# A change to a kernel

A Trainium2 kernel in raw Bass. Each change is traced through the code before it is run; then its result is given, and at the end why.

## The inputs

From the reference program:

~~~python
D_MODEL = 1024
BATCH = 1
SEQ = 512
DEPTH = 2
GRID_W = 64
Q_BLOCK = 128
RET_CHUNK = 128
NORM_EPS = 1e-6
DIFF_HEADS = 4
DIFF_HEAD_DIM = 64
DIFF_V_DIM = 2 * DIFF_HEAD_DIM
DIFF_WIDTH = DIFF_HEADS * DIFF_V_DIM
PARTIAL_ROT_DIM = DIFF_HEAD_DIM // 4
PARTIAL_ROPE_THETA = 500000.0
RET_HEADS = 4
RET_KEY_DIM = 128
RET_VAL_DIM = 128
RET_WIDTH = RET_HEADS * RET_VAL_DIM
RET_ROPE_THETA = 10000.0
GQA_Q_HEADS = 8
GQA_KV_HEADS = 2
GQA_GROUP = GQA_Q_HEADS // GQA_KV_HEADS
GQA_HEAD_DIM = 64
GQA_WIDTH = GQA_Q_HEADS * GQA_HEAD_DIM
AXIAL_DIM = GQA_HEAD_DIM // 2
AXIAL_ROPE_THETA = 10000.0
N_BRANCHES = 3
BRANCH_WIDTH = 512
D_FF = 4 * D_MODEL
IN_COLS = 7424
CTX_LEN = 256
D_MIX = D_MODEL
F_GROUPS = 4
F_GROUP_DIM = 64
F_WIDTH = F_GROUPS * F_GROUP_DIM
MLA_HEADS = 8
QK_NOPE_DIM = 64
QK_ROPE_DIM = 32
V_HEAD_DIM = 64
MLA_WIDTH = MLA_HEADS * V_HEAD_DIM
Q_LORA_RANK = 256
KV_LORA_RANK = 128
CONV_WIDTH = D_MIX - F_WIDTH - MLA_WIDTH
CONV_KERNEL = 31
N_MOD = 6
EPS = 1e-6
def setup_inputs(seed=0):
    out = dict(first_inputs(seed))
    for name, value in second_inputs(seed + 1).items():
        if name != "x":
            out[name + "_2"] = value
    return out
def setup_inputs(seed=0):
    import zlib
    import numpy as np
    out = dict(_drawn_inputs(seed))
    spreads = {}
    factors = {'diff_q_norm': 5.298,
     'diff_k_norm': 5.998,
     'diff_subln': 5.267,
     'ret_group_norm': 7.385,
     'gqa_q_norm': 8.0,
     'gqa_k_norm': 8.0,
     'ctx_2': 8.0,
     'c_ctx_2': 3.646,
     'b_mod_2': 5.203,
     'norm1_g_2': 8.0,
     'q_norm_g_2': 8.0,
     'w_uq_2': 3.764,
     'kv_norm_g_2': 8.0,
     'b_dw_2': 33.455,
     'conv_ln_g_2': 8.0,
     'conv_ln_b_2': 39.998,
     'norm2_g_2': 3.433}
    for name, (base, spread) in spreads.items():
        noise = np.random.default_rng([zlib.crc32(name.encode()), seed]).standard_normal(out[name].shape)
        drawn = base * np.exp(spread * noise) if base else spread * noise
        out[name] = __import__('jax').numpy.asarray(drawn.astype(out[name].dtype))
    for name, factor in factors.items():
        out[name] = (out[name] * factor).astype(out[name].dtype)
    return out
~~~

## The kernel

This version passes the check below. Parts that the changes do not touch are left out, as marked.

~~~python
import math
from contextlib import ExitStack
import numpy as np
import concourse.bass as bass
from concourse import mybir
F32 = mybir.dt.float32
F32R = mybir.dt.float32r
ACT = mybir.ActivationFunctionType
ALU = mybir.AluOpType
AX = mybir.AxisListType
P = 128
SEQ = 512
CTX = 256
ALL = SEQ + CTX
D = 1024
KT = D // P
DEPTH = 2
GRID_W = 64
NORM_EPS = 1e-6
# ... lines 20 to 26 left out
QUARTERS = 4
RAW = 4
# ... lines 29 to 31 left out
ROW = {}
# ... lines 33 to 38 left out
    ROW[_name] = _at
    _at += _rows
PARAM_ROWS = _at
MOD_COLS = 6 * KT
# ... lines 43 to 48 left out
class Step:
    def __init__(self, name, width=0, aux=None, branch=None, chunk=None, column=None, columns=None, d=None, dst=None,
                 gain=None, gate_reuse=None, h=None, hd=None, head=None, index=None, jt=None, kind=None, last=None,
                 layer=None, maps=None, n=None, norm=None, pair=None, part=None, qt=None, root=None, rope=None,
                 scale=None, score=None, slot=None, sq=None, t=None, table=None, tap=None, tile=None, tiles=None,
                 use=None, v=None, what=None):
        self.name, self.width = name, width
        self.aux, self.branch, self.chunk, self.column, self.columns, self.d = aux, branch, chunk, column, columns, d
        self.dst, self.gain, self.gate_reuse, self.h, self.hd, self.head = dst, gain, gate_reuse, h, hd, head
        self.index, self.jt, self.kind, self.last, self.layer, self.maps = index, jt, kind, last, layer, maps
        self.n, self.norm, self.pair, self.part, self.qt, self.root = n, norm, pair, part, qt, root
        self.rope, self.scale, self.score, self.slot, self.sq, self.t = rope, scale, score, slot, sq, t
        self.table, self.tap, self.tile, self.tiles, self.use, self.v = table, tap, tile, tiles, use, v
# ... lines 62 to 67 left out
def head_schedule(layer, num):
# ... lines 69 to 97 left out
    def finish(at, att, kind, h):
# ... lines 99 to 102 left out
        final = put(at + 3.6, "final", head=att)
# ... lines 104 to 108 left out
    for use in ("k", 0, "v", 1, 2, 3):
# ... lines 110 to 128 left out
        for dst, column, scale in (("q", RET_Q, 1.0), ("k", RET_K, P ** -0.5)):
# ... lines 130 to 184 left out
            s.head.chunk, s.head.tile = num["chunk"](), num["tile"]()
# ... lines 186 to 209 left out
            s.turn, s.tile = num["turn"](), last["value_tile"]
# ... lines 211 to 271 left out
            s.chunk, s.tile = num["chunk"](), num["tile"]()
# ... lines 273 to 288 left out
def mixer_schedule(last):
    width = SEQ if last else ALL
# ... lines 291 to 293 left out
    def chunk(use, column, slot=0):
# ... lines 295 to 321 left out
    def turned(h, i):
# ... lines 323 to 429 left out
            s.sq = s.norm.sq = num["sq"](s.norm.tiles)
# ... lines 431 to 438 left out
class Plan:
    def __init__(self):
        num = self.num = {k: Seq() for k in (
            "max head chunk tile rope sq value swish aux root normed rot turn decay unit pair w attend final_sq "
            "conv_in conv_done conv_normed ring y key_rope mla_rope mla_peak mla_column mla_row query_round key_round mla_turned mla_att mla_out mid "
            "rank_normed "
            "gqa mean split final gate norm norm_tile mlp_tile residual x_turn").split()}
        last = {"value_turn": -1, "swish_tile": -1, "final": -1}
        self.layers = []
        for layer in range(DEPTH):
# ... lines 449 to 454 left out
            s.mlp = self.linear(2 * KT * QUARTERS)
            s.mlp.tile_m = num["mlp_tile"](KT * QUARTERS)
            self.layers.append(s)
        self.param_aux = num["aux"]()
        self.first_chunks, self.first_tiles = num["chunk"].n, num["tile"].n
        mark, self.second = {}, []
        for layer in range(DEPTH):
            last_one = layer == DEPTH - 1
            s = Step("layer", layer=layer, last=last_one, width=SEQ if last_one else ALL)
# ... lines 464 to 468 left out
            s.norm2 = self.norm(KT, "mid", s.width)
            s.mlp = self.linear(2 * KT * QUARTERS)
            s.mlp.tile_m = num["mlp_tile"](KT * QUARTERS)
            self.second.append(s)
        self.final = self.norm(KT, "mid", SEQ)
# ... lines 474 to 480 stand in the diff
        n = self.num
        return Step("norm", tiles=tiles, width=width, sq=n["sq"](tiles), aux=n[bank](), root=n["root"](), v=n["split"](tiles),
                    chunk=n["chunk"].n, tile=n["tile"].n, norm=n["norm"]())
    def linear(self, tiles):
        n = self.num
        return Step("linear", tiles=tiles, chunk=n["chunk"](tiles), tile=n["tile"](tiles))
def constants():
# ... lines 488 to 492 left out
    def table(blocks):
        cos, sin = np.ones((P, SEQ)), np.zeros((P, SEQ))
        rot = np.zeros((P, P))
        for at, ang in blocks:
            n = ang.shape[1]
            for half in range(2):
                cos[at + half * n:at + (half + 1) * n] = np.cos(ang).T
# ... lines 500 to 519 left out
    for half in range(2):
# ... lines 521 to 528 left out
    second = {"mla_ropes": np.stack([mcos, msin]).astype(f), "mats2": np.stack([np.ones((P, P)), mrot]).astype(f),
              "dft_features": features.astype(f), "dft_positions": np.stack([np.cos(w), -np.sin(w)]).astype(f)}
    return {**second, "ropes": ropes, "mats": mats, "lag": x.astype(f), "halves_mask": mask.astype(f)}
def build(nc, a, out):
    plan = Plan()
    ctx = ExitStack()
    with ctx:
        def sb(name, shape, dt=F32, scope=ctx):
            return scope.enter_context(nc.sbuf_tensor(name, shape, dt))
        def sem(name):
            return ctx.enter_context(nc.semaphore(name))
# ... lines 540 to 544 left out
        ident = sb("ident", [P, P])
        par = sb("par", [P, P])
# ... lines 547 to 550 left out
        mod = sb("mod", [P, DEPTH, MOD_COLS, 2])
# ... lines 552 to 558 left out
        turn = ExitStack()
# ... lines 560 to 568 left out
        sq = sb("sq", [P, 2, SEQ], scope=one_scope)
        root = sb("root", [P, 2, SEQ], scope=one_scope)
# ... lines 571 to 591 left out
        turned = sb("turned", [P, 2, SEQ], scope=head_scope)
# ... lines 593 to 614 left out
        turn = ExitStack()
# ... lines 616 to 626 left out
        yhi = sb("yhi", [P, KT, ALL], F32R)
        ylo = sb("ylo", [P, KT, ALL], F32R)
        sb("end_of_cacc", [P, 2 * (CONV_OUT - ALL)])
        turn = ExitStack()
        sb("place_of_b7", [P, 4672], scope=turn)
        crow = sb("crow", [P, 2, D], scope=turn)
# ... lines 633 to 635 left out
        turn = ExitStack()
        vv = sb("vv", [P, 6, 512], scope=turn)
        wTx = sb("wTx", [P, 6, SEQ], scope=turn)
        wTc = sb("wTc", [P, 2, CTX], scope=turn)
        dft = sb("dft", [P, 2, 4, SEQ], scope=turn)
        outs = sb("outs", [P, 2, ALL], scope=turn)
# ... lines 642 to 647 stand in the diff
        sq2 = sb("sq2", [P, 2, ALL])
        turn = ExitStack()
        q2r = sb("q2r", [P, ALL], F32R, turn)
        k2r = sb("k2r", [P, ALL], F32R, turn)
        turn.close()
        vst2 = sb("vst2", [P, 2, ALL])
        root2 = sb("root2", [P, ALL])
        mats2 = sb("mats2", [P, 2, P])
# ... lines 656 to 659 left out
        hh = sb("hh", [P, KT, ALL])
# ... lines 661 to 663 left out
        wfour = sb("wfour", [P, 2, 2 * P])
        wpw = sb("wpw", [P, 2, 2 * P])
        cu = sb("cu", [P, 2, CONV_IN])
        q2 = sb("q2", [P, 3, ALL])
        k2 = sb("k2", [P, 2, ALL])
# ... lines 669 to 674 stand in the diff
        raw_in = [sem(f"raw_in{r}") for r in range(RAW)]
        w_hi, w_split, chunk_done = sem("w_hi"), sem("w_split"), sem("chunk_done")
        half_in = sem("half_in")
        param_in, const_in, out_done = sem("param_in"), sem("const_in"), sem("out_done")
        x_in = [sem(f"x_in{half}") for half in range(2)]
        mats_in = sem("mats_in")
        pool_const, x_turned, h_in, par_turned, par_ready = (
            sem("pool_const"), sem("x_turned"), sem("h_in"), sem("par_turned"), sem("par_ready"))
        small_sums, small_exp, small_done = sem("small_sums"), sem("small_exp"), sem("small_done")
        bank_evac = [sem(f"bank_evac{b}") for b in range(2)]
        aux_free = [sem(f"aux_free{b}") for b in range(2)]
        score_free = [sem(f"score_free{b}") for b in range(2)]
        turn_evac, att_free = sem("turn_evac"), sem("att_free")
        sq_ready, sq_used, rstd_ready, qn_ready = sem("sq_ready"), sem("sq_used"), sem("rstd_ready"), sem("qn_ready")
        rot_done, rope_done, turn_done, score_done = sem("rot_done"), sem("rope_done"), sem("turn_done"), sem("score_done")
        max_ready, weights_ready, attended = sem("max_ready"), sem("weights_ready"), sem("attended")
        swish_ready, decay_sum, decay_ready = sem("swish_ready"), sem("decay_sum"), sem("decay_ready")
        fsq_ready, fsq_used, mean_done, gqa_hi = sem("fsq_ready"), sem("fsq_used"), sem("mean_done"), sem("gqa_hi")
        v_ready, hi_ready, lo_ready = sem("v_ready"), sem("hi_ready"), sem("lo_ready")
        pe_passed = sem("pe_passed")
        m_square, m_relu = sem("m_square"), sem("m_relu")
# ... lines 696 to 702 stand in the diff
        mod_made, mod_kept, mod_turned = sem("mod_made"), sem("mod_kept"), sem("mod_turned")
        ring_done, mid_evac = sem("ring_done"), sem("mid_evac")
        y_hi, mla_rope, mla_log = sem("y_hi"), sem("mla_rope"), sem("mla_log")
        mla_column, mla_turned, mla_attended = sem("mla_column"), sem("mla_turned"), sem("mla_attended")
        mla_share, mla_scaled, mla_split = sem("mla_share"), sem("mla_scaled"), sem("mla_split")
        mla_att_free = sem("mla_att_free")
        query_round, key_round = sem("query_round"), sem("key_round")
        turned_free = [sem(f"turned_free{b}") for b in range(2)]
        second_const = sem("second_const")
        rank_normed, conv_zero, conv_sig, conv_in = (
            sem("rank_normed"), sem("conv_zero"), sem("conv_sig"), sem("conv_in"))
        conv_summed, conv_sq, conv_y, conv_gate, conv_out = (
            sem("conv_summed"), sem("conv_sq"), sem("conv_y"), sem("conv_gate"), sem("conv_out"))
        key_rope, context_turned, context_kept = sem("key_rope"), sem("context_turned"), sem("context_kept")
        context_squared, params_turned = sem("context_squared"), sem("params_turned")
        block = ctx.enter_context(nc.Block())
        def bank_wait(eng, sems, n):
            if n >= 2:
                eng.wait_ge(sems[n % 2], n // 2)
        def bank_done(eng, sems, n):
            eng.wait_ge(sems[n % 2], n // 2 + 1)
        def buffer_wait(eng, s, n, depth=2):
            if n >= depth:
                eng.wait_ge(s, n - depth + 1)
# ... lines 727 to 732 stand in the diff
            return [(0, SEQ, 0), (SEQ, ALL + 2, SEQ)]
        def tokens(out, width):
            if width == SEQ:
                return out.rearrange("p (b c) -> p b c", b=2)[:, :, 0:CTX]
            return out[:, 0:ALL]
        def pieces(width, first=0):
            return [(lo, min(lo + 512, width)) for lo in range(first, width, 512)]
        @block.sync
        def _(sp):
            for half in range(2):
                cols = slice(D // 2 * half, D // 2 * (half + 1))
                sp.dma_start(xrow[:, :, cols], a["x"][0][:, cols].rearrange("(t p) d -> p t d", p=P)).then_inc(x_in[half], 16)
            def rows(name, view, at=0, width=P):
                n = view.shape[0]
                sp.dma_start(prow[ROW[name]:ROW[name] + n, at:at + width], view).then_inc(param_in, 16)
# ... lines 748 to 761 left out
            for l in range(DEPTH):
                for i, name in enumerate(("ret_decay_fwd", "ret_decay_bwd")):
                    at = (2 * l + i) * RET_HEADS
                    sp.dma_start(drow[0:1, at:at + RET_HEADS], a[name][l:l + 1]).then_inc(param_in, 16)
                    n += 1
            assert n == PARAM_DMAS
            def slot(chunk):
                if chunk >= RAW:
                    sp.wait_ge(chunk_done, chunk - RAW + 1)
# ... lines 771 to 775 left out
            def second_constants():
                sp.dma_start(crow[:, :, :], a["ctx_2"][0].rearrange("(t p) d -> p t d", p=P)).then_inc(second_in, 16)
# ... lines 778 to 781 left out
                sp.dma_start(mats2[:, :, :], a["mats2"].rearrange("m p c -> p m c")).then_inc(second_in, 16)
                sp.dma_start(dft_features[:, :], a["dft_features"]).then_inc(second_in, 16)
# ... lines 784 to 826 left out
            for s in plan.layers:
                l = s.layer
                def half_chunk(chunk, dst, first, second):
# ... lines 830 to 834 left out
                    sp.wait_ge(half_in, 16 * halves)
                    sp.dma_start(view[1], second).then_inc(raw_in[r], 16)
# ... lines 837 to 866 left out
            first_in = [step for step in plan.second[0].mixer if step.name == "in"][:HI_AHEAD]
            for step in first_in:
                column_chunk(step.chunk, a["w_in_2"][0], step.column)
            for s in plan.second:
                l = s.layer
                if l:
                    before = plan.second[l - 1]
                    sp.wait_ge(chunk_done, before.out.chunk + 1)
# ... lines 875 to 880 left out
                for j in range(HI_AHEAD):
                    column_chunk(s.out.chunk + j, a["w_o_2"][l], P * j)
                sp.wait_ge(chunk_done, last_in + 1)
                for i in range(2):
                    sp.dma_start(dft[:, i], a["dft_positions"][i].rearrange("(k p) c -> p k c", p=P)).then_inc(dft_in, 16)
# ... lines 886 to 894 stand in the diff
            pool.memset(ident[:, :], 0.0).then_inc(pool_const, 1)
            pool.wait_ge(pool_const, 2)
            pool.affine_select(out=ident[:, :], in_=ident[:, :], compare_op=ALU.not_equal, fill=1.0, base=0,
                               pattern=[[-1, P]], channel_multiplier=1).then_inc(pool_const, 1)
            pool.wait_ge(pool_const, 3)
            pool.wait_ge(mod_turned, 2 * KT // RAW * QUARTERS * DEPTH)
# ... lines 901 to 904 left out
        def _(pe):
            def chunk_product(bank, slot, width, tile, x_hi, x_lo, ks, part=None, split=None, ready=None):
# ... lines 907 to 909 left out
                for i, k in enumerate(ks):
                    if part is not None and i not in part:
                        continue
                    if split is not None:
# ... lines 914 to 920 left out
            def pair_product(outs, chunks, x_hi, x_lo, width, split):
                parts = [[w[:, chunk % RAW].rearrange("p (k c) -> p k c", c=P) for w in (whi, wlo)] for chunk in chunks]
                for k in range(KT):
                    pe.wait_ge(lo_ready, split + k + 1)
                    for out, (whs, wls) in zip(outs, parts):
# ... lines 926 to 931 left out
                        if k == KT - 1:
                            last.then_inc(chunk_done, 1)
# ... lines 934 to 943 left out
            def first_sum(k):
                pe.wait_ge(sq_ready, k + 1)
                pe.matmul(ps[:, AUX, :], mats[:, 4, :], sq[:, k % 2], start=(k == 0), stop=(k == KT - 1)).then_inc(sq_used, 1)
# ... lines 947 to 995 left out
            for s in plan.layers:
                if s.layer:
                    norm(s.norm1)
                for step in s.heads:
# ... lines 1000 to 1034 left out
                    elif step.name == "score":
# ... lines 1036 to 1039 left out
                        for m in range(2):
                            rows = slice(64 * m, 64 * (m + 1))
# ... lines 1042 to 1056 left out
                    elif step.name == "attend":
# ... lines 1058 to 1064 left out
                        for t in range(4):
                            if step.kind == "gqa":
                                for m in range(2):
                                    rows = slice(64 * m, 64 * (m + 1))
# ... lines 1069 to 1148 left out
            def wide_chunk_product(out, slot, x_hi, x_lo, parts, ready=None, ks=range(KT)):
                whs = whi[:, slot].rearrange("p (k c) -> p k c", c=P)
                wls = wlo[:, slot].rearrange("p (k c) -> p k c", c=P)
                for k in ks:
                    if ready is not None and k in ready:
                        pe.wait_ge(*ready[k])
                    for lo, hi, at in parts:
                        pe.matmul(out[:, at:at + hi - lo], whs[:, k], x_hi[:, k, lo:hi], start=(k == 0), stop=False)
                    for lo, hi, at in parts:
                        pe.matmul(out[:, at:at + hi - lo], whs[:, k], x_lo[:, k, lo:hi], start=False, stop=False)
                    for lo, hi, at in parts:
                        last = pe.matmul(out[:, at:at + hi - lo], wls[:, k], x_hi[:, k, lo:hi], start=False,
                                         stop=(k == KT - 1))
                return last
            def plain_pieces(width):
                return [(lo, hi, lo) for lo, hi in pieces(width)]
            def wide_norm(n):
                pe.wait_ge(sq_used, n.sq + n.tiles)
                if n.aux:
                    pe.wait_ge(mid_evac, n.aux)
                for lo, hi in pieces(n.width):
                    total = root[:, n.root % 2] if n is plan.second[0].norm1 and lo == 0 else root2[:, lo:hi]
                    last = pe.matmul(mid[:, lo:hi], mats2[:, 0, :], total, start=True, stop=True)
                last.then_inc(norm_summed, 1)
            for s in plan.second:
# ... lines 1174 to 1176 left out
                for step in s.mixer:
# ... lines 1178 to 1203 left out
                    elif name == "fourier_features":
# ... lines 1205 to 1207 left out
                        for i in range(2):
                            tok = P * (2 * step.index + i)
# ... lines 1210 to 1242 left out
                    elif name == "values":
                        pe.wait_ge(rank_normed, s.marks["normed", "kv"])
                        bank_wait(pe, bank_evac, step.tile)
                        for i in range(2):
                            tok = P * (2 * step.index + i)
# ... lines 1248 to 1327 left out
                    elif name == "conv_mean":
# ... lines 1329 to 1335 left out
                        last.then_inc(ring_done, 1)
                    elif name == "conv_norm":
                        pe.wait_ge(conv_sq, step.conv + 1)
                        bank_wait(pe, bank_evac, step.tile)
# ... lines 1340 to 1343 left out
                        last.then_inc(ring_done, 1)
                    elif name == "conv_map":
                        pe.wait_ge(conv_out, s.layer + 1)
                        bank_wait(pe, bank_evac, step.tile)
# ... lines 1348 to 1351 left out
                        last.then_inc(ring_done, 1)
# ... lines 1353 to 1356 left out
                with pe.Fori(0, KT // RAW) as i:
                    for b in range(RAW):
                        chunk, tile = s.out.chunk + b, s.out.tile + b
                        pe.wait_ge(w_split, RAW * i + (chunk + 1))
                        pe.wait_ge(bank_evac[tile % 2], RAW // 2 * i + tile // 2)
                        wide_chunk_product(ring(tile), chunk % RAW, yhi, ylo, plain_pieces(s.width),
                                           ready=None if b else made).then_inc(chunk_done, 1)
                def wide_up_or_down(q, half, i, b):
                    chunk, tile = s.mlp.chunk + KT * half + b, s.mlp.tile + KT * half + b
                    made = {k: (m_lo, KT * q + (s.mlp.tile_m + max(k, 5) + 3)) for k in (0, 6, 7)}
                    x_hi, x_lo = (yhi, ylo) if half else (u2hi, u2lo)
                    pe.wait_ge(w_split, 2 * KT * q + RAW * i + (chunk + 1))
                    pe.wait_ge(bank_evac[tile % 2], KT * q + RAW // 2 * i + tile // 2)
                    parts = plain_pieces(s.width) if half else shifted_pieces(s.width)
                    wide_chunk_product(ring(tile), chunk % RAW, x_hi, x_lo, parts,
                                       made if half and b == 0 else None).then_inc(chunk_done, 1)
                pe.wait_ge(w_split, s.mlp.chunk + 2)
                for b, k in STAGGERED:
# ... lines 1375 to 1377 left out
                    if (b, k) == (0, 4):
                        wide_norm(s.norm2)
                    pe.wait_ge(lo_ready, s.norm2.v + k + 1)
                    last = wide_chunk_product(ring(tile), chunk % RAW, u2hi, u2lo, shifted_pieces(s.width), ks=[k])
                    if k == KT - 1:
                        last.then_inc(chunk_done, 1)
                for n in range(2, KT):
                    wide_up_or_down(0, 0, n // RAW, n % RAW)
# ... lines 1386 to 1408 stand in the diff
                act.preload_act_table_set("natural_log_exp_and_others")
            load_exp_and_log()
            act.dma_start(mats[:, :, :], a["mats"].rearrange("m p c -> p m c")).then_inc(mats_in, 16)
            for k in range(KT):
                act.wait_ge(x_turned, k + 1)
                act.activation(h[:, k, :], ps[:, k % 2, :], ACT.Copy).then_inc(h_in, 1)
            def weight_hi(chunk, turn=0):
                r = chunk % RAW
                act.wait_ge(raw_in[r], 16 * turn + (16 * (chunk // RAW) + 16))
                act.activation(whi[:, r], wraw[:, r], ACT.Copy).then_inc(w_hi, 1)
            def hi_after(chunk):
                if chunk + HI_AHEAD < plan.chunks:
                    weight_hi(chunk + HI_AHEAD)
# ... lines 1422 to 1432 left out
            act.activation(par[:, :], ps[:, TURN, 0:P], ACT.Copy).then_inc(par_ready, 1)
            act.activation(small[:, 0:16], ps[:, SCORE, 0:16], ACT.Exp).then_inc(small_exp, 1)
            def root_of(n_root, aux, count, eps, use):
# ... lines 1436 to 1439 left out
                act.activation(r, ps[:, AUX + aux % 2], ACT.Ln, scale=1.0 / count, bias=eps).then_inc(aux_free[aux % 2], 1)
                bank_done(act, aux_free, aux)
                act.activation(r, r, ACT.Exp, scale=-0.5).then_inc(rstd_ready, 1)
            def squares(n, first, chunk, dst, src, width):
                def tile_square(i, b):
                    tile, slot = first + b, (n.sq + b) % 2
                    act.wait_ge(bank_evac[tile % 2], RAW // 2 * i + (tile // 2 + 1))
                    act.wait_ge(sq_used, RAW * i + (n.sq + b - 1))
                    act.sem_inc(act_passed, 1)
                    j = RAW * i + b
                    at = bass.ds(j, 1) if not isinstance(j, int) else slice(j, j + 1)
                    act.activation(dst[:, slot:slot + 1, 0:width], src[:, at, 0:width], ACT.Square)\
                        .then_inc(sq_ready, 1)
                whole = KT // RAW - (chunk + KT + HI_AHEAD > plan.chunks)
                with act.Fori(0, whole) as i:
                    for b in range(RAW):
                        tile_square(i, b)
                        weight_hi(chunk + b + HI_AHEAD, i)
                if whole < KT // RAW:
                    for b in range(RAW):
                        tile_square(whole, b)
                        hi_after(chunk + RAW * whole + b)
# ... lines 1462 to 1488 left out
            for s in plan.layers:
# ... lines 1490 to 1495 left out
                for step in s.heads:
                    if step.name == "hi":
                        hi_after(s.norm1.chunk + step.index)
                    elif step.name == "project":
                        act.wait_ge(chunk_done, step.chunk + 1)
                        bank = ps[:, step.tile % 2]
                        if step.use in ("normed", "plain"):
# ... lines 1503 to 1507 left out
                            act.activation(rawb[:, r.n % 2], bank, ACT.Copy,
                                           scale=1.0 if r.normed else step.scale)\
# ... lines 1510 to 1640 left out
            def wide_norm(n, shift=None):
                act.wait_ge(norm_summed, n.norm + 1)
                wide_root(n.root, mid[:, 0:n.width], (mid_evac, n.aux + 1), D, NORM_EPS, (v_ready, n.v + n.tiles))
                act.wait_ge(chunk_done, n.chunk)
                for j in range(n.tiles if shift else 0):
                    act.wait_ge(v_ready, n.v + j + 1)
                    for v, (lo, hi) in enumerate(pieces(n.width)):
                        last = act.activation(u2hi[:, j, lo:hi], vst2[:, (n.v + j) % 2, lo:hi], ACT.Identity,
                                              bias=mod[:, shift[0], shift[1] + j, v:v + 1])
                    last.then_inc(hi_ready, 1)
            def conv_parts(width):
                return [(lo, hi, lo + 2 * PAD if lo else 0) for lo, hi in pieces(width)]
            for s in plan.second:
                l = s.layer
                wide_norm(s.norm1, (l, 0))
                for step in s.mixer:
# ... lines 1657 to 1687 left out
                    elif name == "fourier_features":
                        act.wait_ge(ring_done, step.ring + 1)
                        scale = (64 * (SEQ if step.index < 2 else CTX)) ** -0.5
# ... lines 1691 to 1759 left out
                    elif name == "conv_norm":
                        act.wait_ge(ring_done, step.ring + 1)
                        wide_root(step.root, ring(step.tile)[:, 0:w], tile_free(step.tile), 2 * P, NORM_EPS,
                                  (conv_y, l + 1))
                    elif name == "conv_swish":
                        act.wait_ge(conv_y, l + 1)
                        for t in range(2):
                            b = ROW["conv_ln_b_2"] + 2 * l + t
                            for lo, hi, at in conv_parts(w):
                                last = act.activation(cu[:, t, lo:hi], cacc[:, t, at:at + hi - lo], ACT.Sigmoid,
                                                      bias=par[:, b:b + 1])
                        last.then_inc(conv_gate, 1)
                        load_exp_and_log()
                for j in range(KT):
# ... lines 1774 to 1777 left out
                    for v, (lo, hi) in enumerate(pieces(s.width)):
                        last = act.activation(u2hi[:, j, lo:hi], hh[:, j, lo:hi], ACT.Copy,
                                              scale=modgain[:, l, 1, j, v:v + 1])
                    last.then_inc(hi_ready, 1)
                    buffer_wait(act, sq_used, s.norm2.sq + j)
                    act.activation(sq2[:, (s.norm2.sq + j) % 2, 0:s.width], hh[:, j, 0:s.width], ACT.Square)\
                        .then_inc(sq_ready, 1)
# ... lines 1785 to 1788 left out
                def wide_up(q):
                    act.wait_ge(chunk_done, 2 * KT * q + s.mlp.chunk)
                    act.sem_inc(act_passed, 1)
                    with act.Fori(0, KT // RAW) as i:
                        for b in range(RAW):
                            tile = KT * q + RAW * i + (s.mlp.tile_m + b)
                            m = vst2[:, b % 2:b % 2 + 1, 0:s.width]
                            n = s.mlp.tile + b
                            act.wait_ge(bank_evac[n % 2], KT * q + RAW // 2 * i + (n // 2 + 1))
                            for v, (lo, hi) in enumerate(pieces(s.width)):
                                last = act.activation(m[:, 0, lo:hi], m[:, 0, lo:hi], ACT.Relu, bias=shifts[:, b % 2, v:v + 1])
                            last.then_inc(m_relu, 1)
                            act.wait_ge(m_relu, KT * q + RAW * i + (KT * QUARTERS * l + b + 1))
                            act.activation(m, m, ACT.Square).then_inc(m_square, 1)
                            act.wait_ge(m_square, tile + 1)
                            act.sem_inc(act_passed, 1)
                            act.activation(yhi[:, bass.ds(RAW * i + b, 1), 0:s.width], m, ACT.Copy).then_inc(m_hi, 1)
                            weight_hi(s.mlp.chunk + b + HI_AHEAD, 2 * KT // RAW * q + i)
                with act.Fori(0, QUARTERS - 1) as q:
                    wide_up(q)
                    with act.Fori(0, KT // RAW) as i:
# ... lines 1810 to 1823 stand in the diff
            links = [0]
            def link(ins):
                links[0] += 1
                ins.then_inc(dve_linked, 1)
                dve.wait_ge(dve_linked, links[0])
            dve.sem_inc(mod_kept, MOD_GROUP)
            for j in range(KT):
                dve.wait_ge(h_in, j + 1)
                buffer_wait(dve, sq_used, j)
                dve.tensor_tensor(sq[:, j % 2], h[:, j], h[:, j], ALU.mult).then_inc(sq_ready, 1)
            def small_parameters():
                dve.wait_ge(par_ready, 1)
                dve.wait_ge(const_in, 16 * CONST_DMAS)
                for l in range(DEPTH):
                    link(dve.tensor_tensor(small[:, 24 + l:25 + l], par[:, ROW["lam_q"] + l:ROW["lam_q"] + l + 1],
                                           par[:, ROW["lam_k"] + l:ROW["lam_k"] + l + 1], ALU.mult))
# ... lines 1840 to 1861 left out
            def weight_lo(chunk, turn=0):
                dve.wait_ge(w_hi, RAW * turn + (chunk + 1))
                r = chunk % RAW
                dve.tensor_tensor(wlo[:, r], wraw[:, r], whi[:, r].bitcast(F32), ALU.subtract).then_inc(w_split, 1)
# ... lines 1866 to 1872 left out
            def rest(n, dst, hi, v=None):
                dve.wait_ge(hi_ready, n + 1)
                dve.tensor_tensor(dst, vst[:, n % 2] if v is None else v, hi.bitcast(F32), ALU.subtract).then_inc(lo_ready, 1)
# ... lines 1876 to 1901 left out
            def modulation(l):
                bias = par_mod[:, MOD_COLS * l:MOD_COLS * (l + 1)].unsqueeze(2).broadcast_to([P, MOD_COLS, 2])
# ... lines 1904 to 2091 left out
            def wide_inverse_root(n_root, width):
                dve.wait_ge(rstd_ready, n_root + 1)
                return root2[:, 0:width]
            def wide_norm(n, l, which):
                r = wide_inverse_root(n.root, n.width)
                def rest(j):
                    dve.wait_ge(hi_ready, n.v + j + 1)
                    for v, (lo, hi) in enumerate(pieces(n.width)):
                        shift = mod[:, l, 3 * KT * which + j, v:v + 1]
                        last = dve.scalar_tensor_tensor(u2lo[:, j, lo:hi], vst2[:, (n.v + j) % 2, lo:hi], shift,
                                                        u2hi[:, j, lo:hi].bitcast(F32), ALU.add, ALU.subtract)
                    last.then_inc(lo_ready, 1)
                for j in range(n.tiles):
                    buffer_wait(dve, lo_ready, n.v + j)
                    for v, (lo, hi) in enumerate(pieces(n.width)):
                        last = dve.scalar_tensor_tensor(vst2[:, (n.v + j) % 2, lo:hi], hh[:, j, lo:hi],
                                                        modgain[:, l, which, j, v:v + 1], r[:, lo:hi], ALU.mult, ALU.mult)
                    last.then_inc(v_ready, 1)
                    if j:
                        rest(j - 1)
                rest(n.tiles - 1)
# ... lines 2113 to 2120 left out
            for s in plan.second:
# ... lines 2122 to 2249 left out
                for j in range(KT):
                    lo_before(s.out.chunk + j)
                    dve.wait_ge(chunk_done, s.out.chunk + j + 1)
# ... lines 2253 to 2262 left out
                dve.sem_inc(v_ready, KT)
                r = wide_inverse_root(s.norm2.root, s.width)
                def wide_up(q):
                    with dve.Fori(0, KT // RAW) as i:
                        for b in range(RAW):
                            tile = s.mlp.tile + b
                            dve.wait_ge(chunk_done, 2 * KT * q + RAW * i + (s.mlp.chunk + b + 1))
# ... lines 2270 to 2279 left out
                            dve.tensor_tensor(ylo[:, bass.ds(RAW * i + b, 1), 0:s.width],
                                              vst2[:, b % 2:b % 2 + 1, 0:s.width],
                                              yhi[:, bass.ds(RAW * i + b, 1), 0:s.width].bitcast(F32), ALU.subtract)\
                                .then_inc(m_lo, 1)
                def wide_down(q, i, b):
                    dve.wait_ge(chunk_done, 2 * KT * q + RAW * i + (s.mlp.chunk + KT + b + 1))
                    add_tile(s, s.mlp.tile + b, RAW * i + b, 5)
                with dve.Fori(0, QUARTERS - 1) as q:
                    wide_up(q)
                    with dve.Fori(0, KT // RAW) as i:
                        for b in range(RAW):
                            weight_lo(s.mlp.chunk + KT + b + LO_AHEAD, 2 * KT // RAW * q + i)
                            wide_down(q, i, b)
# ... lines 2293 to 2310 stand in the diff
def kernel(**inputs):
    import concourse.bacc as bacc
    from concourse.bass_utils import run_bass_kernel_spmd
    nc = bacc.Bacc("TRN2", target_bir_lowering=False, num_devices=1, dynamic_dma_scratch_size=1024)
    arrays, aps = {}, {}
    for name, value in {**inputs, **constants()}.items():
# ... lines 2317 to 2320 left out
    out = nc.dram_tensor("out", (1, SEQ, D), F32, kind="ExternalOutput").ap()
    build(nc, aps, out)
    return run_bass_kernel_spmd(nc, [arrays], core_ids=[0]).results[0]["out"]
~~~

## The check

Each version is built for the chip and then run in the instruction-level simulator with its race detector on. The run must end, and the outputs must be finite and agree with the reference within bounds. A version can fail by a data race, a semaphore race, a deadlock, NaN or inf, wrong values, a read of memory that it has not written, or a refusal by the build. The simulator fills memory that was never written with NaN and refuses most reads of bytes that still belong to an earlier tile.

## Change 1, to the kernel above

~~~diff
--- before.py
+++ after.py
@@ -474,7 +474,6 @@
         for parts, after in ((self.layers, self.second[0].norm1), (self.second, self.final)):
             for s, t in zip(parts, parts[1:] + [None]):
                 s.next_norm = t.norm1 if t else after
-        self.final_tile, self.final_ring = num["tile"](KT), num["ring"](KT)
         self.chunks = num["chunk"].n
         assert self.chunks % RAW == 0
     def norm(self, tiles, bank="aux", width=SEQ):
@@ -642,6 +641,8 @@
         turn.close()
         turn = ExitStack()
         yrow = sb("yrow", [P, 4, D], scope=turn)
+        sb("rest_of_u2hi", [P, KT * (ALL + 2) - 4 * D], scope=turn)
+        gained = sb("gained", [P, KT, SEQ], scope=turn)
         turn.close()
         u2hi = sb("u2hi", [P, KT, ALL + 2], F32R)
         u2lo = sb("u2lo", [P, KT, ALL + 2], F32R)
@@ -669,6 +670,7 @@
         columns = sb("columns", [P, CSUM + 6])
         negmax2 = sb("negmax2", [P, 2, 6])
         shifts = sb("shifts", [P, 2, 2])
+        token_root = sb("token_root", [P, 4])
         ps = ctx.enter_context(nc.psum_tensor("ps", [P, 8, 512], F32))
         AUX, SCORE, TURN, ATT = 2, 4, 6, 7
         TURNED, OUT = 4, 6
@@ -696,7 +698,10 @@
         norm_summed = sem("norm_summed")
         root_uses = {}
         m_hi, m_lo, act_passed, dve_linked = sem("m_hi"), sem("m_lo"), sem("act_passed"), sem("dve_linked")
-        y_ready = sem("y_ready")
+        final_part, final_added, final_squared = sem("final_part"), sem("final_added"), sem("final_squared")
+        final_gained, final_summed, final_log = sem("final_gained"), sem("final_summed"), sem("final_log")
+        final_root, final_turned = sem("final_root"), sem("final_turned")
+        y_even, y_odd = sem("y_even"), sem("y_odd")
         second_in, static_in, dft_in = sem("second_in"), sem("static_in"), sem("dft_in")
         silu_sig_ready, silu_ready = sem("silu_sig_ready"), sem("silu_ready")
         mod_in = [sem(f"mod_in{b}") for b in range(MOD_GROUP)]
@@ -727,6 +732,12 @@
         def ring(n):
             return ps[:, 2 * (n % 2):2 * (n % 2) + 2, :].rearrange("p b c -> p (b c)")
         mid = ps[:, 4:6, :].rearrange("p b c -> p (b c)")
+        sixth = 2 * ((plan.second[-1].mlp.tile + KT * QUARTERS * 2 - 2) % 2)
+        def token_rows(t):
+            first = (4, 6, sixth, 2 - sixth)[t]
+            return ps[:, first:first + 2, :].rearrange("p b c -> p (b c)")
+        def half_sums(half):
+            return ps[:, sixth + half, 3 * P:3 * P + 4]
         def shifted_pieces(width):
             if width == SEQ:
                 return [(0, CTX, 0), (CTX, SEQ + 2, SEQ)]
@@ -886,9 +897,10 @@
                 for j in range(HI_AHEAD, KT):
                     column_chunk(s.out.chunk + j, a["w_o_2"][l], P * j)
                 mlp_chunks(s.mlp.chunk, a["w_mlp1_2"][l], a["w_mlp2_2"][l])
-            sp.wait_ge(y_ready, KT)
-            sp.dma_start(out[0].rearrange("(t p) d -> p t d", p=P), yrow[:, :, :]).then_inc(out_done, 16)
-            sp.wait_ge(out_done, 16)
+            for t in range(4):
+                sp.wait_ge(y_odd if t % 2 else y_even, t // 2 + 1)
+                sp.dma_start(out[0, P * t:P * (t + 1), :], yrow[:, t, :]).then_inc(out_done, 16)
+            sp.wait_ge(out_done, 64)
         @block.gpsimd
         def _(pool):
             pool.memset(ones_row[:, :], 1.0).then_inc(pool_const, 1)
@@ -1386,23 +1398,56 @@
                 with pe.Fori(0, KT // RAW) as i:
                     for b in range(RAW):
                         wide_up_or_down(0, 1, i, b)
-                with pe.Fori(1, QUARTERS) as q:
+                with pe.Fori(1, QUARTERS - s.last) as q:
                     for half in range(2):
                         with pe.Fori(0, KT // RAW) as i:
                             for b in range(RAW):
                                 wide_up_or_down(q, half, i, b)
-            wide_norm(plan.final)
-            for j in range(KT):
-                pe.wait_ge(v_ready, plan.final.v + j + 1)
-                n = plan.final_tile + j
-                if j < 2:
-                    bank_wait(pe, bank_evac, n)
-                else:
-                    pe.wait_ge(y_ready, j - 1)
-                for t in range(4):
-                    last = pe.transpose(ring(n)[:, P * t:P * (t + 1)], vst2[:, (plan.final.v + j) % 2, P * t:P * (t + 1)],
-                                        ident[:, :])
-                last.then_inc(ring_done, 1)
+            with pe.Fori(0, KT // RAW) as i:
+                for b in range(RAW):
+                    wide_up_or_down(QUARTERS - 1, 0, i, b)
+            for j in range(KT - 2):
+                wide_up_or_down(QUARTERS - 1, 1, j // RAW, j % RAW)
+            def down_half(j, half):
+                chunk, tile = s.mlp.chunk + s.mlp.tiles - KT + j, s.mlp.tile + s.mlp.tiles - KT + j
+                pe.wait_ge(w_split, chunk + 1)
+                pe.wait_ge(bank_evac[tile % 2], tile // 2)
+                wide_chunk_product(ring(tile), chunk % RAW, yhi, ylo, [(CTX * half, CTX * (half + 1), 512 * half)])\
+                    .then_inc(final_part, 1)
+            def sums_of(half, squares):
+                for t in range(2):
+                    tok = slice(P * (2 * half + t), P * (2 * half + t + 1))
+                    for x in squares:
+                        rows = root2[:, tok] if x is None else sq2[:, (plan.final.sq + x) % 2, tok]
+                        last = pe.matmul(half_sums(half)[:, 2 * t:2 * t + 2], rows, mats2[:, 0, 0:2], start=x is None,
+                                         stop=x == KT - 1)
+                return last
+            def turn_rows(t, tiles):
+                for j in tiles:
+                    last = pe.transpose(token_rows(t)[:, P * j:P * (j + 1)], gained[:, j, P * t:P * (t + 1)], ident[:, :])
+                return last
+            down_half(KT - 2, 0)
+            down_half(KT - 1, 0)
+            down_half(KT - 2, 1)
+            pe.wait_ge(sq_used, plan.final.sq + KT - 2)
+            pe.wait_ge(final_squared, 2)
+            sums_of(0, (None, KT - 2, KT - 1)).then_inc(final_summed, 1)
+            pe.wait_ge(final_gained, KT)
+            for t in range(2):
+                turn_rows(t, range(KT)).then_inc(final_turned, 1)
+            down_half(KT - 1, 1)
+            pe.wait_ge(final_log, 1)
+            turn_rows(2, range(4))
+            turn_rows(3, range(4))
+            pe.wait_ge(final_gained, KT + 1)
+            turn_rows(2, range(4, KT - 1))
+            pe.wait_ge(final_squared, 4)
+            sums_of(1, (None, KT - 2, KT - 1)).then_inc(final_summed, 1)
+            turn_rows(3, range(4, KT - 1))
+            pe.wait_ge(final_gained, KT + 2)
+            turn_rows(3, range(KT - 1, KT)).then_inc(final_turned, 1)
+            pe.wait_ge(final_log, 2)
+            turn_rows(2, range(KT - 1, KT)).then_inc(final_turned, 1)
         @block.scalar
         def _(act):
             def load_exp_and_log():
@@ -1810,14 +1855,46 @@
                         for b in range(RAW):
                             weight_hi(s.mlp.chunk + KT + b + HI_AHEAD, 2 * KT // RAW * q + i)
                 wide_up(QUARTERS - 1)
-                squares(s.next_norm, s.mlp.tile + s.mlp.tiles - KT, s.mlp.chunk + s.mlp.tiles - KT, sq2, hh,
-                        s.next_norm.width)
-            wide_norm(plan.final)
-            for j in range(KT):
-                n = plan.final_tile + j
-                act.wait_ge(ring_done, plan.final_ring + j + 1)
-                act.activation(yrow[:, :, P * j:P * (j + 1)], ring(n)[:, 0:SEQ].rearrange("p (t c) -> p t c", c=P),
-                               ACT.Copy).then_inc(y_ready, 1)
+                if not s.last:
+                    squares(s.next_norm, s.mlp.tile + s.mlp.tiles - KT, s.mlp.chunk + s.mlp.tiles - KT, sq2, hh,
+                            s.next_norm.width)
+            def gain_of(j, lo, hi):
+                g = ROW["final_norm_g_2"] + j
+                act.activation(gained[:, j, lo:hi], hh[:, j, lo:hi], ACT.Copy, scale=par[:, g:g + 1])\
+                    .then_inc(final_gained, 1)
+            def half_tile(j, half):
+                lo, hi = CTX * half, CTX * (half + 1)
+                act.wait_ge(final_added, 2 * half + j - KT + 3)
+                act.activation(sq2[:, (plan.final.sq + j) % 2, lo:hi], hh[:, j, lo:hi], ACT.Square).then_inc(final_squared, 1)
+                gain_of(j, lo, hi)
+            def half_root(half):
+                r = token_root[:, 2 * half:2 * half + 2]
+                act.wait_ge(final_summed, half + 1)
+                act.activation(r, half_sums(half)[:, 0:4:2], ACT.Ln, scale=1.0 / D, bias=NORM_EPS).then_inc(final_log, 1)
+                act.wait_ge(final_log, half + 1)
+                act.activation(r, r, ACT.Exp, scale=-0.5).then_inc(final_root, 1)
+            def rows_out(t, turned):
+                act.wait_ge(final_root, t // 2 + 1)
+                act.wait_ge(final_turned, turned)
+                act.activation(yrow[:, t, :], token_rows(t), ACT.Copy, scale=token_root[:, t:t + 1]).then_inc(y_even, 1)
+            for j in range(KT - 2):
+                chunk, tile = s.mlp.chunk + s.mlp.tiles - KT + j, s.mlp.tile + s.mlp.tiles - KT + j
+                act.wait_ge(bank_evac[tile % 2], tile // 2 + 1)
+                act.wait_ge(sq_used, plan.final.sq + j - 1)
+                act.activation(sq2[:, (plan.final.sq + j) % 2, 0:SEQ], hh[:, j, 0:SEQ], ACT.Square).then_inc(sq_ready, 1)
+                if j == 0:
+                    act.wait_ge(chunk_done, chunk)
+                gain_of(j, 0, SEQ)
+                hi_after(chunk)
+            act.wait_ge(sq_used, plan.final.sq + KT - 2)
+            half_tile(KT - 2, 0)
+            half_tile(KT - 1, 0)
+            half_root(0)
+            half_tile(KT - 2, 1)
+            rows_out(0, 1)
+            half_tile(KT - 1, 1)
+            half_root(1)
+            rows_out(2, 4)
         @block.vector
         def _(dve):
             dve.sem_inc(m_lo, 2)
@@ -2293,18 +2370,27 @@
                 q = QUARTERS - 1
                 wide_up(q)
                 total = clear_sum(s.next_norm, root2)
-                for j in range(KT):
+                for j in range(KT - 2 * s.last):
                     lo_before(s.mlp.chunk + s.mlp.tiles - KT + j)
                     wide_down(q, j // RAW, j % RAW)
                     sum_square(s.next_norm, total, sq2, j // RAW, j % RAW, s.next_norm.width)
-            n = plan.final
-            r = wide_inverse_root(n.root, SEQ)
-            for j in range(KT):
-                if j >= 2:
-                    dve.wait_ge(ring_done, plan.final_ring + j - 1)
-                g = ROW["final_norm_g_2"] + j
-                dve.scalar_tensor_tensor(vst2[:, (n.v + j) % 2, 0:SEQ], hh[:, j, 0:SEQ], par[:, g:g + 1], r, ALU.mult,
-                                         ALU.mult).then_inc(v_ready, 1)
+            def half_added(j, half):
+                lo, hi = CTX * half, CTX * (half + 1)
+                n = s.mlp.tile + s.mlp.tiles - KT + j
+                dve.wait_ge(final_part, 2 * half + j - KT + 3)
+                dve.scalar_tensor_tensor(hh[:, j, lo:hi], ring(n)[:, 512 * half:512 * half + CTX],
+                                         mod[:, s.layer, 5 * KT + j, 0:1], hh[:, j, lo:hi], ALU.mult, ALU.add)\
+                    .then_inc(final_added, 1)
+            def rows_out(t, turned):
+                dve.wait_ge(final_root, t // 2 + 1)
+                dve.wait_ge(final_turned, turned)
+                dve.tensor_scalar(yrow[:, t, :], token_rows(t), token_root[:, t:t + 1], None, ALU.mult).then_inc(y_odd, 1)
+            half_added(KT - 2, 0)
+            half_added(KT - 1, 0)
+            half_added(KT - 2, 1)
+            rows_out(1, 2)
+            half_added(KT - 1, 1)
+            rows_out(3, 3)
 SECOND_DMAS = 5
 PARAM_DMAS = 11 + 2 + 1 + 8 + 4 + 4
 CONST_DMAS = 3
~~~

### Trace

1. The hunks, in order.
   - Plan: `final_tile` and `final_ring` go. `plan.final` stays.
   - SBUF: `rest_of_u2hi` and `gained` join the `turn` scope laid under `u2hi`/`u2lo`. `token_root` [P, 4] is new.
   - Semaphores: `y_ready` goes; eight `final_*`, `y_even` and `y_odd` arrive.
   - PSUM: `sixth`, `token_rows` and `half_sums` name banks 0 to 7.
   - SP: four output DMAs replace one.
   - PE: quarter 3 of the last layer is taken out of the q loop, its down tiles are unrolled, down tiles 6 and 7 go by halves, then sums and transposes.
   - ACT: a static square/gain loop, half tiles, roots and row copies.
   - DVE: six down tiles, four half additions, two row scalings.

2. Aliases. `yrow` is 4·1024 = 4096 words and the filler is 8·770 − 4096 = 2064, so `gained` begins at word 6160, exactly where `u2lo` begins. It has 4096 words against the 6160 of `u2lo`, and yrow's lies inside `u2hi`. Can `gained` be written while PE still reads `u2lo`? The first write follows `act.wait_ge(chunk_done, chunk)` with chunk = mlp.chunk+56, which needs every up chunk of quarter 3. Later down products read `yhi`/`ylo`. DVE's old writes of `u2lo` reached PE through `lo_ready`. DVE's write of `yrow[:, 1]` follows `final_turned`, later on PE than all `u2hi` reads. Closed. `token_root` adds 16 bytes; the total cannot be formed.

3. PE loop bounds. `QUARTERS - s.last` is 4 for layer 0 and 3 for layer 1. The trailing code is outside `for s`, so `s` is the last layer. Up, q=3, i=1, b=3 waits for `w_split` at 48+4+mlp.chunk+4 = mlp.chunk+56, which is chunk 55 plus one. Down j=5 becomes i=1, b=1: 48+4+(mlp.chunk+8+1)+1 = mlp.chunk+62, chunk 61 plus one. `down_half(7, ·)` uses chunk mlp.chunk+63. Indices agree.

4. Do chunks 62 and 63 get split when DVE's loop stops at j=5? It needs `lo_before` to run two ahead. The value of `LO_AHEAD` is left out. PE's `pe.wait_ge(w_split, s.mlp.chunk + 2)` comes before any MLP chunk is done, which fits two ahead, but lines between are left out too. On ACT, `hi_after(chunk)` for j=0..5 reaches 63 if `HI_AHEAD` is at least 2. Nothing printed contradicts either. SP needs only `chunk_done` at chunk 63−4+1 = 60, so the missing increments for 62 and 63 starve no printed wait.

5. Square counts. DVE makes six `sum_square` calls. The old PE norm waited for `n.sq + n.tiles` after eight calls with no trailer, so one increment per call fits. PE and ACT wait for final.sq+6. ACT at j=5 waits for final.sq+4, which releases the slot of j=3. Slots of j=4 and 5 are free before `half_tile(6, 0)` through the wait for final.sq+6. `root2` then holds tiles 0..5. The dropped `act_passed` increments have no printed waiter; helper lines are left out.

6. Half-product handshake. PE raises `final_part` as (6,0)=1, (7,0)=2, (6,1)=3, (7,1)=4. DVE waits for 2·half+j−5: 1, 2, 3, 4. ACT waits for `final_added` with the same numbers. `final_gained` is 6 after the loop, then 7, 8, 9, 10 in that order. The gate `mod[:, s.layer, 5 * KT + j, 0:1]` takes column 0, as one 512-wide piece has v=0.

7. Banks; take sixth=0. Tile 6 has banks 0/1 by half, tile 7 has 2/3. `down_half` waits for `tile // 2`, so tiles 4 and 5 are evacuated; each half stays in its own bank. `sums_of(0)` writes bank 0 columns 384:388. Is DVE still reading bank 0 for (6,0)? `final_squared` ≥ 2 follows `final_added` ≥ 2, so no. DVE may be reading (6,1) in bank 1, another bank. ACT's `half_root(0)` reads bank 0 while PE writes banks 4 to 7 and bank 3; `pe.wait_ge(final_log, 1)` precedes `turn_rows(2, range(4))` in bank 0. Closed.

8. Banks 2 and 3 for row 3: j=0..3 lands in bank 2, whose (7,0) sum was read before `final_added` 2. j=4..6 lands in bank 3 after `final_squared` ≥ 4, hence after DVE's (7,1) read. Row 2, j=4..6, enters bank 1 columns 0:384 after `final_gained` 9, which follows `final_added` 3. `sums_of(1)` then uses columns 384:388. `half_root(1)` reads bank 1 while PE stays in bank 3. Row 2, j=7 overwrites columns 384:512 only after `final_log` ≥ 2. No conflict.

9. Written bits. The Trainium skill's PSUM page says `first_mm` clears bits, not data, over the whole bank. In `sums_of`, does the start for t=1 spoil t=0? The t=0 chain (None, 6, 7) is finished, and its data remain. `sums_of(1)` clears bits under transposes already complete in bank 1, and nothing accumulates there later. Harmless.

10. Earlier owners of banks 4 to 7. `mid` in 4/5 was last read by ACT for norm2; PE's `m_lo` waits are downstream of that root. Banks 6/7 belong to the mixer, whose final readers are left out; the `made` wait before the output product and the whole MLP stand between.

11. Values. `sums_of` uses squares [feature, token] as stationary and two columns of `mats2[:, 0]`, the all-ones matrix, giving [token, 2]. `[:, 0:4:2]` takes columns 0 and 2 for t=0,1, then scale 1/D and the −0.5 exponent. Token t·128+p lands in `token_root[p, t]`, matching rows of `token_rows(t)`. `gained` carries the norm gain per feature, which is a partition there. Both factors appear once. All eight feature blocks of each row are written: 0..7, 0..7, then 0..3/4..6/7 twice.

12. Same-engine hazards. ACT Ln to Exp on `token_root` is guarded by `final_log` ≥ half+1, and Exp to the copy's scale by `final_root`. DVE's scalar read waits for `final_root` too. Square and gain read `hh` after `bank_evac` or `final_added`. Sound.

13. Cycle check. ACT: (6,0), (7,0), root 0, (6,1), row 0, (7,1), root 1, row 2. Root 0 needs PE's sums, which need `sq_used` at final.sq+6 and squares 2. Row 0 needs `final_turned` 1, after gain 8. DVE's row 1 needs `final_turned` 2 and `final_root` 1, both before anything PE takes from (7,1). PE then needs gain 9, squares 4, gain 10, log 2, all obtainable. No cycle. PE raises 3 for row 3 and 4 for row 2, as `rows_out(3, 3)` and `rows_out(2, 4)` expect.

14. Legality and output. fp32 transposes write fp32 to PSUM. ACT and DVE read PSUM and write SBUF, with one PSUM tensor input at most. Copy, Square, Ln and Exp follow `load_exp_and_log()`. `y_even` is raised only by ACT and `y_odd` only by DVE, so no wait can be met by the wrong row. The DMA page warns about partial counts on a shared semaphore; `out_done` is waited only at its full total, 4·16 = 64.

15. Weighing. No fault follows from the printed lines. The riskiest new access is row 2's last block over `half_sums(1)`, closed by `pe.wait_ge(final_log, 2)`. Residual risk lies in the unseen look-ahead constants, `act_passed` users and SBUF total. The forecast is a pass.

Verdict before the run: it passes the check (chance of passing: 85 in 100).

### Result

The version passed the check. It also gave the right result on a Trainium2 chip.

## Why change 1 passed

A near version failed with a data race:

~~~text
PsumBankConflict: PSUM bank conflict (core 0): DVE READ(ps) and the earlier PE WRITE(ps) both use PSUM bank 1, partitions 0-31, and nothing orders them: the earlier instruction is PE instruction #16164 and engine DVE is only synchronized with PE instructions through #16153.
Prior Instruction I-14045 :  PE Matmult out=[dt.float32@ps_set+768:[[4096, 128], [1, 128]]] in=[dt.float32@ident_set:[[128, 128], [1, 128]], dt.float32@gained_set+3328:[[4096, 128], [1, 128]]] start_tensor_calc=True stop_tensor_calc=True is_transpose=True tile_size=(128, 128) tile_position=(0, 0) 
[cut]
~~~

From that version to this one:

~~~diff
--- before.py
+++ after.py
@@ -733,9 +733,10 @@
             return ps[:, 2 * (n % 2):2 * (n % 2) + 2, :].rearrange("p b c -> p (b c)")
         mid = ps[:, 4:6, :].rearrange("p b c -> p (b c)")
+        sixth = 2 * ((plan.second[-1].mlp.tile + KT * QUARTERS * 2 - 2) % 2)
         def token_rows(t):
-            first = (4, 6, 0, 2)[t]
+            first = (4, 6, sixth, 2 - sixth)[t]
             return ps[:, first:first + 2, :].rearrange("p b c -> p (b c)")
         def half_sums(half):
-            return ps[:, half, 3 * P:3 * P + 4]
+            return ps[:, sixth + half, 3 * P:3 * P + 4]
         def shifted_pieces(width):
             if width == SEQ:
~~~

The tightest point is that PE transposes token rows into banks whose down-projection sums DVE has only just read. Row 2 needs tile 6's banks. Its blocks 4 to 6 wait only for `pe.wait_ge(final_gained, KT + 1)`, which follows DVE's `final_added` 3, the read of tile 6's second half. Row 3 can take tile 7's banks, because its blocks 4 to 6 come after `pe.wait_ge(final_squared, 4)`, hence after `final_added` 4. `first = (4, 6, sixth, 2 - sixth)[t]` keeps that pairing for either tile parity.

The near version fixed row 2 at banks 0/1. Its message names a transpose at ps+768, which is bank 1, column 256, from gained+3328 = 6·512 + 256: tile 6, row 2. With `sixth` = 0 the near lines would equal the passing ones, so `sixth` is 2 here and tile 7 holds banks 0/1. The DVE read is then `half_added(KT - 1, 1)`, the only late DVE read of bank 1, since row 1 is read from banks 6/7 and row 3 from 2/3; it is ordered only by `final_part` 4. #16153 fits that product's last matmul, and #16164 is 11 later: 4 + 4 + 3 transposes. The message supplies the rule, and the Trainium skill's PSUM page agrees that two engines in one bank and quadrant collide. The passing version also ran correctly on a chip; the near one has no printed chip run.

The trace in hindsight. Steps 7 and 8 decided it: they tied each row's late blocks to the DVE read that frees the bank. Step 7's "take sixth=0. Tile 6 has banks 0/1 by half, tile 7 has 2/3" is false for this plan. The near run implies `sixth` = 2, so tile 6 has banks 2/3 and tile 7 has 0/1; the bank numbers of steps 7 to 9 swap accordingly. The orders survive, since rows and sums move with `sixth`, but the other parity was never tried. Step 15 named row 2's last block as the riskiest access; the pairing of rows with tiles was the nearer one. Steps 4, 5 and 10 rested partly on left-out lines, and step 2 left the space total open; the pass settles those for the build and simulator.

To carry over. When a new PSUM use reuses banks that a ring assigns by tile parity, derive its bank from the same parity, and check under both parities that its wait covers the last read of that bank.
